# A change to a kernel

A Trainium2 kernel in Tile. Each change is traced through the code before it is run; then its result is given, and at the end why.

## The reference

~~~python
import math
import jax, jax.numpy as jnp
from jax import lax
import numpy as np
D_MODEL = 2048
BATCH = 1
SEQ = 512
DEPTH = 1
CHUNK = 64
Q_BLOCK = 128
HEAD_DIM = 128
D_MIX = D_MODEL
D_SB = D_MIX // 2
D_CH = D_MIX - D_SB
N_HEADS_SB = D_SB // HEAD_DIM
N_HEADS_CH = D_CH // HEAD_DIM
LEFT_CHUNKS = 8
BAND = LEFT_CHUNKS + 1
REL_CLIP = 256
N_REL = REL_CLIP + CHUNK
D_IN = 4 * D_SB + 4 * D_CH
NORM_EPS = 1e-6
NEG_BIG = -1e30
kernel_name = "hybrid_stickbreak_chunkband_trunk"
def rms_norm(x, g):
    xf = x.astype(jnp.float32)
    y = xf * lax.rsqrt(jnp.mean(xf * xf, axis=-1, keepdims=True) + NORM_EPS)
    return (y * g.astype(jnp.float32)).astype(x.dtype)
def split_heads(t, n_heads):
    b, s, _ = t.shape
    return t.reshape(b, s, n_heads, HEAD_DIM).transpose(0, 2, 1, 3)
def merge_heads(t):
    b, h, s, d = t.shape
    return t.transpose(0, 2, 1, 3).reshape(b, s, h * d)
def stick_breaking_attention(q, k, v):
    seq = q.shape[2]
    scale = q.shape[-1] ** -0.5
    outs = []
    for blk in range(seq // Q_BLOCK):
        t0 = blk * Q_BLOCK
        t1 = t0 + Q_BLOCK
        qb = q[:, :, t0:t1]
        kb = k[:, :, :t1]
        vb = v[:, :, :t1]
        z = jnp.einsum('bhtd,bhsd->bhts', qb, kb).astype(jnp.float32) * scale
        t_idx = jnp.arange(t0, t1)[:, None]
        s_idx = jnp.arange(t1)[None, :]
        causal = s_idx < t_idx
        log_stay = jnp.where(causal, jax.nn.log_sigmoid(-z), 0.0)
        after = lax.cumsum(log_stay, axis=3, reverse=True) - log_stay
        w = jnp.where(causal, jnp.exp(jax.nn.log_sigmoid(z) + after), 0.0)
        outs.append(jnp.einsum('bhts,bhsd->bhtd', w.astype(v.dtype), vb))
    return jnp.concatenate(outs, axis=2)
def chunk_band_attention(q, k, v, q_gain, k_gain, rel_table):
    b, h, seq, d = q.shape
    nc = seq // CHUNK
    q = rms_norm(q, q_gain)
    k = rms_norm(k, k_gain)
    qc = q.reshape(b, h, nc, CHUNK, d)
    pad = ((0, 0), (0, 0), (LEFT_CHUNKS * CHUNK, 0), (0, 0))
    kc = jnp.pad(k, pad).reshape(b, h, nc + LEFT_CHUNKS, CHUNK, d)
    vc = jnp.pad(v, pad).reshape(b, h, nc + LEFT_CHUNKS, CHUNK, d)
    band_idx = jnp.arange(nc)[:, None] + jnp.arange(BAND)[None, :]
    kband = kc[:, :, band_idx].reshape(b, h, nc, BAND * CHUNK, d)
    vband = vc[:, :, band_idx].reshape(b, h, nc, BAND * CHUNK, d)
    scores = jnp.einsum('bhcid,bhcpd->bhcip', qc, kband).astype(jnp.float32) * (d ** -0.5)
    i_pos = np.arange(CHUNK)[:, None]
    p_pos = np.arange(BAND * CHUNK)[None, :]
    dist = LEFT_CHUNKS * CHUNK + i_pos - p_pos
    rel_idx = np.clip(dist, -(CHUNK - 1), REL_CLIP) + (CHUNK - 1)
    bias = rel_table.astype(jnp.float32)[:, rel_idx]
    scores = scores + bias[None, :, None]
    valid = jnp.repeat(band_idx >= LEFT_CHUNKS, CHUNK, axis=1)
    scores = jnp.where(valid[None, None, :, None, :], scores, NEG_BIG)
    probs = jax.nn.softmax(scores, axis=-1)
    out = jnp.einsum('bhcip,bhcpd->bhcid', probs.astype(v.dtype), vband)
    return out.reshape(b, h, seq, d)
def setup_inputs(seed: int = 0) -> dict:
    key = jax.random.key(seed)
    ks = jax.random.split(key, 8)
    x = jax.random.normal(ks[0], (BATCH, SEQ, D_MODEL), jnp.float32)
    norm_g = 1.0 + 0.02 * jax.random.normal(ks[1], (DEPTH, D_MODEL), jnp.float32)
    w_in = jax.random.normal(ks[2], (DEPTH, D_MODEL, D_IN), jnp.float32) * D_MODEL ** -0.5
    q_norm_g = 1.0 + 0.02 * jax.random.normal(ks[3], (DEPTH, HEAD_DIM), jnp.float32)
    k_norm_g = 1.0 + 0.02 * jax.random.normal(ks[4], (DEPTH, HEAD_DIM), jnp.float32)
    rel_bias = 0.1 * jax.random.normal(ks[5], (DEPTH, N_HEADS_CH, N_REL), jnp.float32)
    w_out = jax.random.normal(ks[6], (DEPTH, D_MIX, D_MODEL), jnp.float32) * D_MIX ** -0.5
    return {"x": x, "norm_g": norm_g, "w_in": w_in, "q_norm_g": q_norm_g,
            "k_norm_g": k_norm_g, "rel_bias": rel_bias, "w_out": w_out}
def reference(x, norm_g, w_in, q_norm_g, k_norm_g, rel_bias, w_out):
    splits = np.cumsum([D_SB, D_SB, D_SB, D_SB, D_CH, D_CH, D_CH])
    for layer in range(DEPTH):
        h = rms_norm(x, norm_g[layer])
        proj = jnp.einsum('bsd,de->bse', h, w_in[layer])
        qa, ka, va, ga, qb, kb, vb, gb = jnp.split(proj, splits, axis=-1)
        ya = stick_breaking_attention(split_heads(qa, N_HEADS_SB),
                                      split_heads(ka, N_HEADS_SB),
                                      split_heads(va, N_HEADS_SB))
        yb = chunk_band_attention(split_heads(qb, N_HEADS_CH),
                                  split_heads(kb, N_HEADS_CH),
                                  split_heads(vb, N_HEADS_CH),
                                  q_norm_g[layer], k_norm_g[layer], rel_bias[layer])
        mixed = jnp.concatenate([merge_heads(ya) * jax.nn.silu(ga),
                                 merge_heads(yb) * jax.nn.silu(gb)], axis=-1)
        x = x + jnp.einsum('bse,ed->bsd', mixed, w_out[layer])
    return x
_drawn_inputs = setup_inputs
def setup_inputs(seed=0):
    import zlib
    import numpy as np
    out = dict(_drawn_inputs(seed))
    spreads = {}
    factors = {'norm_g': 6.422, 'q_norm_g': 8.0, 'k_norm_g': 8.0, 'rel_bias': 8.0}
    for name, (base, spread) in spreads.items():
        noise = np.random.default_rng([zlib.crc32(name.encode()), seed]).standard_normal(out[name].shape)
        drawn = base * np.exp(spread * noise) if base else spread * noise
        out[name] = __import__('jax').numpy.asarray(drawn.astype(out[name].dtype))
    for name, factor in factors.items():
        out[name] = (out[name] * factor).astype(out[name].dtype)
    return out
~~~

## The kernel

This version passes the check below. Parts that the changes do not touch are left out, as marked.

~~~python
import heapq
from contextlib import ExitStack
import concourse.bass as bass
import concourse.tile as tile
from concourse import mybir
from concourse._compat import with_exitstack
F32 = mybir.dt.float32
F32R = mybir.dt.float32r
BF16 = mybir.dt.bfloat16
AF = mybir.ActivationFunctionType
ALU = mybir.AluOpType
PSUM = bass.MemoryType.PSUM
P = 128
S = 512
D = 2048
NT = S // P
NK = D // P
HD = 128
NH = 8
NG = 8
REL_CLIP = 256
CHUNK = 64
EPS = 1e-6
NEG_BIG = -1e30
SCALE = HD ** -0.5
TABLES = "natural_log_exp_and_others"
H = 256
NP = 7
NU = 4 * NG
NR = 4
NJ = 8
WINOGRAD = (("A11", "B11", 0), ("A12", "B21", 1), ("s3", "T3", 2), ("A22", "T4", 7), ("s1", "T1", 3),
            ("s4", "B22", 6), ("s2", "T2", 4))
LAST = tuple(WINOGRAD[i] for i in (0, 1, 2, 6, 4, 5, 3))
FIRST = tuple(WINOGRAD[i] for i in (0, 1, 6, 2, 4, 3, 5))
PLAIN = (("A11", "B11", 1), ("A11", "B12", 6), ("A21", "B11", 7), ("A21", "B12", 5),
         ("A12", "B21", 1), ("A12", "B22", 6), ("A22", "B21", 7), ("A22", "B22", 5))
ALONE = {1: 0, 6: 1, 7: 2, 5: 3}
BOTH = (("A11", "B1", 1), ("A21", "B1", 7), ("A12", "B2", 1), ("A22", "B2", 7))
COVERS = dict(B1=("B11", "B12"), B2=("B21", "B22"))
TWO = {1: (1, 6), 7: (7, 5)}
TOKENS = dict(B11=0, B21=1, B22=2, T1=3, T3=4, T2=5, T4=6)
SLOT = dict(A11=0, A21=1, s3=1, A12=4, A22=5, s1=8, s2=9, s4=12)
PLAIN_STEPS = 8
SPARE = (5, 6, 7)
WARM = 8
@with_exitstack
def trunk_kernel(ctx: ExitStack, tc: tile.TileContext, xT, xn, wi, wqk, wo, ng, qg, kg, rel, out):
    nc = tc.nc
    cp = ctx.enter_context(tc.tile_pool(name="cp", bufs=1))
    wp = ctx.enter_context(tc.tile_pool(name="wp", bufs=1))
    ps = ctx.enter_context(tc.tile_pool(name="ps", bufs=1, space=PSUM))
    dp = ctx.enter_context(tc.tile_pool(name="dp", bufs=1, space=bass.MemoryType.DRAM))
    ctx.enter_context(tc.manual_schedule())
    act, dve, pe, sp, pool = nc.scalar, nc.vector, nc.tensor, nc.sync, nc.gpsimd
    def single(shape, name, dt=F32):
        return cp.tile(shape, dt, tag=name, name=name)
    def tmp(shape, tag, name, dt=F32, bufs=1):
        return wp.tile(shape, dt, tag=tag, name=name, bufs=bufs)
# ... lines 60 to 70 left out
    R = single([P, S], "R")
    banks = ps.tile([P, 8, S], F32, tag="banks", name="banks")
    halves = banks.rearrange("p a (b c) -> p (a b) c", c=H)
    mixd = [dp.tile([P, S], F32, tag=f"mixd{i}", name=f"mixd{i}") for i in range(2 * NG)]
    sp.dma_start(ng_t, ng)
    clock = [0.0]
    events, ready, waiting = [], dict(PE=[], DVE=[], ACT=[], POOL=[], SP=[]), []
    busy = dict.fromkeys(ready, 0.0)
    held = dict.fromkeys(ready, 0.0)
# ... lines 80 to 82 left out
    def later(t, fn):
        count[0] += 1
        heapq.heappush(events, (t, count[0], fn))
    class Op:
        def __init__(self, engine, cost, fn, due=None, lag=0.0, quick=False):
            self.engine, self.cost, self.fn, self.lag, self.quick = engine, cost, fn, lag, quick
            self.due = due if callable(due) else (lambda d=clock[0] + LATE if due is None else due: d)
            self.hold = False
    LATE = 5.0
    RATE, LANDING = 290e3, 2.4
    def DV(w, fn, due=None, n=1):
        return Op("DVE", (0.075 + 1.04e-3 * w) * n, fn, due)
    def AC(w, fn, due=None, n=1):
        return Op("ACT", (0.085 + 0.85e-3 * w) * n, fn, due)
    def STT(w, fn, due=None):
        return Op("DVE", 0.13 + 1.04e-3 * w, fn, due)
    def M(cost, fn):
        return Op("PE", cost, fn, 0.0)
    def G(cost, fn, due=None):
        return Op("POOL", cost, fn, due)
    def L_(nbytes, fn, due=None):
        return Op("SP", 0.47, fn, due, lag=nbytes)
    def advance(gen, rank):
        r = next(gen, None)
        if r is None:
            return
        if isinstance(r, Op):
            wait = 0.06 if r.engine != "PE" else 1.4 if position[0] < at_step[step_of[NU - 4, 0]] else 0.4
            later(clock[0] + wait, lambda: ready[r.engine].append((r, gen, rank, count[0])))
        else:
            waiting.append((rank, r, gen))
    def spawn(gen, rank=(0,)):
        advance(gen, rank)
    def issue(engine, op):
        op.fn()
        busy[engine] = clock[0] + op.cost
        if op.lag:
            dma_free[0] = max(dma_free[0], clock[0] + op.cost) + op.lag / RATE
            return busy[engine] if op.quick else dma_free[0] + LANDING
        return busy[engine] + (0.17 if engine == "PE" else 0.1)
    def schedule(next_product):
        while True:
            while True:
                go_on = False
                for w in sorted(waiting, key=lambda w: w[0]):
                    if w in waiting and w[1]():
                        waiting.remove(w)
                        advance(w[2], w[0])
                        go_on = True
                if not go_on:
                    break
            for e in ready:
                if busy[e] > clock[0] + 1e-9:
                    continue
                if ready[e]:
                    k = min(ready[e], key=lambda k: (k[0].due(), k[3]))
                    if clock[0] < held[e] - 1e-9 and k[0].due() > clock[0] + 1.5:
                        continue
                    ready[e].remove(k)
# ... lines 142 to 145 left out
                    if op.hold:
                        held[e] = busy[e] + 0.2
                        later(held[e], lambda: None)
                elif e == "PE":
                    op = next_product()
                    if op is not None:
                        later(issue(e, op), op.after)
                        later(busy[e], lambda: None)
            if not events:
                break
            clock[0] = events[0][0]
            while events and events[0][0] <= clock[0] + 1e-9:
                heapq.heappop(events)[2]()
    sequence = list(range(NU))
    sequence[-5:] = [NU - 4, NU - 3, NU - 5, NU - 2, NU - 1]
    steps_ = [(u, r) for u in sequence[2:] for r in range(NR)]
    steps_ = [(u, r) for r in range(NR) for u in range(2)] + steps_
    steps_ += [(NU + q, j) for q in range(4) for j in range(NJ)]
    NS = len(steps_)
    def chunk(u):
        g, kind = u // 4, u % 4
        return (16 if g % 2 else 0) + kind * 4 + g // 2
    def rows(n):
        u, r = steps_[n]
        if u < NU:
            return (wi[chunk(u), h + r // 2, :, r % 2 * 2:r % 2 * 2 + 2, :] for h in (0, 2))
        q, i, h = u - NU, r // 2, r % 2
        return (wo[2 * i + k, q, :, h, :].rearrange("p (a b) -> p a b", b=H) for k in (1, 0))
    program = []
    at_step = {}
    def put(n, a, names):
        at_step.setdefault(n, len(program))
        program.extend((n, x, a) for x in names)
    def plain(u, r):
        return u < 2 or u == NU and r < PLAIN_STEPS
    def alone(u):
        return plain(u, (NR if u < NU else NJ) - 1)
    for n, (u, r) in enumerate(steps_):
        names = (BOTH if u < NU else PLAIN) if plain(u, r) else LAST if r == (NR if u < NU else NJ) - 1 else FIRST if u > NU and r == 0 else WINOGRAD
        if n == 0:
            for kk in range(2):
                put(n, 0, [x + ((kk,),) for x in names])
        elif u < NU:
            put(n, 0, names)
        elif u == NU + 3 and r > NJ - 3:
            if r == NJ - 1:
                for a in range(2):
                    for x in LAST:
                        for n_ in (n - 1, n):
                            put(n_, a, (x,))
        elif r in (0, NJ - 1):
            for a in range(2):
                put(n, a, names)
        else:
            for x in names:
                for a in range(2):
                    put(n, a, (x,))
    at_part, last_use, last_half = {}, {}, {}
    def filled(x):
        return TWO[x[2]] if x[1] in COVERS else (x[2],)
    for k, (n, x, a) in enumerate(program):
        at_part.setdefault((n, SLOT[x[0]] // 8), k)
        last_use[n, SLOT[x[0]] // 8] = k
        for y in filled(x):
            last_half[steps_[n][0], a, y] = k
    having = [[n for n in range(NS) if (n, p_) in at_part] for p_ in range(2)]
    step_of = {s_: n for n, s_ in enumerate(steps_)}
    blocks = [1 if steps_[n][0] >= NU or len(x) > 3 else 2 for n, x, a in program]
    takes = [(0.71 if x[1] in COVERS else 0.37) * b_ for (n, x, a), b_ in zip(program, blocks)]
    begins = [0.0]
    for t_ in takes:
        begins.append(begins[-1] + t_)
    position = [0]
    def need(k, before=0.0):
        return lambda: clock[0] + begins[k] - begins[position[0]] - before
    wt_, whl = {}, {}
    def load(n, i, kk=None):
        if n not in wt_:
            wt_[n] = tmp([P, 14 * P], "wt", f"wt{n}", bufs=3)
        x = slice(0, 2) if kk is None else slice(kk, kk + 1)
        sp.dma_start(wt_[n][:, 2 * i * H:2 * (i + 1) * H].rearrange("p (a b) -> p a b", b=H)[:, x, :], list(rows(n))[i][:, x, :])
        if i and kk != 0:
            done.add(("loading", n))
    def some(x, first, *steps):
        v = x[:, first * P:(first + 1) * P]
        return bass.AP(tensor=v.tensor, offset=v.offset, ap=[v.ap[0]] + [[d * P, 2] for d in steps] + [[1, P]])
    def step_weights(n):
        yield lambda: n == 0 or ("loading", n - 1) in done
        yield lambda: n < 3 or ("split", n - 3, 0) in done and (("split", n - 3, 1) in done or (n - 3, 1) not in at_part)
        k = at_part[n, 0]
        if n < 2:
            for kk in range(2) if n == 0 else (None,):
                for i in range(2):
                    k_ = k + 2 * i + 4 * (kk or 0)
                    yield Op("SP", 0.47, lambda: load(n, i, kk), need(k_, 8), lag=P * (2048 if kk is None else 1024), quick=True)
                    spawn(landed_half(n, k_, i, kk), (0, n, i))
            return
        def both():
            for i in range(2):
                load(n, i)
        yield Op("SP", 0.94, both, need(k, 7), lag=P * 4096)
        if plain(*steps_[n]):
            yield from split(n, 0, k)
        else:
            yield from sums(n, k, at_part[n, 1])
    def landed_half(n, k, i, kk):
        at_ = dma_free[0] + LANDING
        later(at_, lambda: None)
        yield lambda: clock[0] >= at_ - 1e-9
        yield from split(n, 0, k, i, kk)
    def sums(n, k0, k1):
        t = wt_[n]
        yield DV(512, lambda: dve.tensor_tensor(out=some(t, 8, -7, 2), in0=some(t, 5, -5, 2), in1=some(t, 1, 0, 2), op=ALU.add),
                need(k0, 4))
        spawn(split(n, 0, k0), (0, n))
        yield DV(256, lambda: dve.tensor_tensor(out=some(t, 9, 2), in0=some(t, 8, 2), in1=some(t, 0, 2), op=ALU.add), need(k1, 4))
        yield DV(256, lambda: dve.tensor_tensor(out=some(t, 12, 1), in0=some(t, 9, 2), in1=some(t, 4, 2), op=ALU.add), need(k1, 3.5))
        yield from split(n, 1, k1)
    def split(n, part, k, piece=None, kk=None):
        w = (8 * P, 6 * P)[part]
        c = slice(0, w) if piece is None else slice(piece * w // 2, (piece + 1) * w // 2)
        if kk is not None:
            c = slice(c.start + kk * H, c.start + (kk + 1) * H)
        t = wt_[n][:, part * 8 * P + c.start:part * 8 * P + c.stop]
        i = having[part].index(n)
        yield lambda: ((i < 1 or ("hi", having[part][i - 1], part) in done)
                       and (i < 2 or position[0] > last_use[having[part][i - 2], part]))
        def hi():
            if (n, part) not in whl:
                whl[n, part] = [tmp([P, w], f"{x_}{part}", f"{x_}{part}_{n}", F32R, bufs=2) for x_ in ("wh", "wl")]
                done.add(("hi", n, part))
            act.copy(whl[n, part][0][:, c], t)
        yield AC(c.stop - c.start, hi, need(k, 2.6))
        h, l = whl[n, part]
        yield DV(c.stop - c.start, lambda: dve.tensor_tensor(out=l[:, c], in0=t, in1=h[:, c].bitcast(F32), op=ALU.subtract),
                 need(k, 0.5))
        for x in (2,) if part else (0, 1) if piece is None else (piece,):
            done.add(("w", n, x) if kk is None else ("w", n, x, kk))
        if part or all(("w", n, x) in done or all(("w", n, x, y) in done for y in range(2)) for x in range(2)):
            done.add(("split", n, part))
    def weights(n, name, kk=None):
        a, d = SLOT[name], 1 if name == "s4" else 2
        x = whl[n, a // 8]
        a %= 8
        if kk is None:
            return [some(v, a, d) for v in x]
        a = (a + kk * d) * P
        return [v[:, a:a + P] for v in x]
    XH, XL = {}, {}
    XB, xb_tiles = {}, {}
    STAGE = "cq", "ck", "cv", "cg"
    def xb(j):
        tag, i = ("v", j - 6) if j > 5 else (("wth", "wtl")[j // 3], j % 3)
        if tag not in xb_tiles:
            shape = dict(v=[P, 2, S]).get(tag, [P, 13, P])
            xb_tiles[tag] = tmp(shape, tag, f"xb{tag}", F32R)
        t = xb_tiles[tag].rearrange("p a b -> p (a b)")[:, i * S:(i + 1) * S]
        XB[j] = [t[:, :H], t[:, H:]]
        return XB[j]
    def activations(j, mixed):
        if mixed:
            g = j // 2 * 2
            yield lambda: (("store", g, j % 2) in done and ("store", g + 1, j % 2) in done
                           and position[0] > at_step[step_of[NU - 1, j // 2]] + 6)
            yield lambda: all(emptied(t_, NG - 1) for t_ in STAGE[:2]) if j % 2 == 0 else ("scores", 2 * NG - 1) in done
            k = at_step[step_of[NU, j]]
            kt, dt = at_step[step_of[NU + plain(NU, j), j]], 0
        else:
            k = at_step[step_of[0, j // 2]] + (len(BOTH) if j == 1 else 0)
            kt, dt = (at_step[step_of[0, j // 2 + 2]], 8) if j < 4 else (at_step[step_of[2, j // 2]], 0)
        lot = ("stage", j % 2 if mixed else j % 4)
        yield lambda: lot not in done
        done.add(lot)
        if mixed and j % 2:
            rt = tmp([P, 2, 4 * H], "qk", f"x{j}{mixed}")
            r, t = rt[:, 0, :], rt[:, 1, :]
        elif mixed:
            r, t = (tmp([P, 4 * H], t_, f"x{t_}{j}{mixed}") for t_ in STAGE[:2])
        else:
            r, t = tmp([P, 4 * H], STAGE[j % 4], f"x{j}"), None
        h = XH[j] = wp.tile([P, 7, H], F32R, tag=f"xh{j}", name=f"xh{j}", bufs=1)
        l = XL[j] = wp.tile([P, 7, H], F32R, tag=f"xl{j}", name=f"xl{j}", bufs=1)
        f = lambda x: x.rearrange("p a b -> p (a b)")
        a, b = (mixd[NJ + j], mixd[j]) if mixed else (xT[:, j, :], xT[:, j + NJ, :])
        queue, engine = (act, "ACT") if j == 0 and not mixed else (sp, "SP")
        first = lambda: queue.dma_start(r.rearrange("p (a b) -> p a b", b=H)[:, 0:4:3, :], a.rearrange("p (a b) -> p a b", b=H))
        second = lambda: queue.dma_start(r[:, H:3 * H], b)
        one = ("B11",), f(h[:, :1]), f(l[:, :1])
        spawn(raw(j, mixed, Op(engine, 0.47, first, need(k, 10), lag=P * 2048), r, k,
                  [(0, 1) + one] + ([(3, 4, ("B12",)) + ((f(h[:, 6:]), f(l[:, 6:])) if not mixed else (None, None))] if not mixed or plain(NU, j) else []), j, not mixed), (0, 0, j))
        spawn(raw(j, mixed, Op(engine, 0.47, second, need(k, 9), lag=P * 2048), r, k + (4 if mixed else 2),
                  [(1, 3, ("B21", "B22"), f(h[:, 1:3]), f(l[:, 1:3]))], j + NJ, not mixed), (0, 0, j))
        yield lambda: all(("scaled", j, i, mixed) in done for i in (j, j + NJ))
        if mixed:
            two = lambda x: x.rearrange("p (a b) -> p a b", b=H)
            yield DV(512, lambda: dve.tensor_tensor(out=two(t[:, :2 * H]), in0=r[:, None, 3 * H:].to_broadcast([P, 2, H]),
                                                   in1=two(r)[:, 0:3:2, :], op=ALU.subtract), need(kt, dt + 4))
            yield DV(256, lambda: dve.tensor_tensor(out=t[:, 2 * H:3 * H], in0=t[:, :H], in1=r[:, 2 * H:3 * H], op=ALU.subtract), need(kt, dt + 4))
            yield DV(256, lambda: dve.tensor_tensor(out=t[:, 3 * H:], in0=t[:, 2 * H:3 * H], in1=r[:, H:2 * H], op=ALU.add), need(kt, dt + 4))
        else:
# ... lines 346 to 348 left out
            shape = [P, 2, S] if tag == "v" else [P, 13, P]
            t = tmp(shape, tag, f"xt{j}").rearrange("p a b -> p (a b)")[:, :4 * H]
            q = lambda x, i: x[:, i * H:(i + 1) * H]
            g1, g2 = ng_t[:, j:j + 1], ng_t[:, j + NJ:j + NJ + 1]
# ... lines 353 to 356 left out
        if not mixed:
            spawn(released(j, lot), (0, 0, j))
            yield lambda: position[0] >= at_step[step_of[1, j // 2]] + len(BOTH)
        yield AC(1024, lambda: act.copy(f(h[:, 3:]), t), need(kt, dt + 2.6))
        yield DV(1024, lambda: dve.tensor_tensor(out=f(l[:, 3:]), in0=t, in1=f(h[:, 3:]).bitcast(F32), op=ALU.subtract), need(kt, dt + 0.5))
        done.update(("x", j, x, mixed) for x in ("T1", "T2", "T3", "T4"))
        if not mixed:
            done.remove(("sums", tag))
        names = ("B11", "B21") + (("B12",) if not mixed or plain(NU, j) else ())
        yield lambda: all(("x", j, x, mixed) in done for x in names)
        if mixed:
            done.remove(lot)
        done.add(("staged", j, mixed))
    def released(j, lot):
        yield lambda: all(("x", j, x, 0) in done for x in ("B11", "B12", "B21"))
        done.remove(lot)
        done.add(("released", j))
    def raw(j, mixed, load_, r, k, parts, channels, scaled):
        yield load_
        for x in parts:
            g_ = None
            if scaled:
                g_ = ng_t[:, channels:channels + 1]
                if x[2] == ("B12",):
                    s_ = r[:, 3 * H:]
                    if j:
                        yield AC(H, lambda: act.activation(s_, s_, AF.Copy, scale=g_), need(k, 3.5))
                    else:
                        yield DV(H, lambda: dve.tensor_scalar(out=s_, in0=s_, scalar1=g_, scalar2=None, op0=ALU.mult), need(k, 3.5))
                    done.add(("scaled", j, channels, mixed))
                    g_ = None
            spawn(raw_split(j, mixed, r, k, g_, *x), (0, 0, j))
        done.add(("scaled", j, channels, mixed))
    def raw_split(j, mixed, r, k, gain, x0, x1, names, h, l):
        if h is None:
            yield lambda: ("values", 2 * NG - 1) in done
            h, l = xb(j)
        s_ = r[:, x0 * H:x1 * H]
        if gain is None:
            yield AC((x1 - x0) * H, lambda: act.copy(h, s_), need(k, 2.6))
            yield DV((x1 - x0) * H, lambda: dve.tensor_tensor(out=l, in0=s_, in1=h.bitcast(F32), op=ALU.subtract), need(k, 0.5))
        else:
            yield AC((x1 - x0) * H, lambda: act.activation(h, s_, AF.Copy, scale=gain), need(k, 2.6))
            yield STT((x1 - x0) * H, lambda: dve.scalar_tensor_tensor(out=l, in0=s_, scalar=gain, in1=h.bitcast(F32), op0=ALU.mult,
                                                                    op1=ALU.subtract), need(k, 0.5))
        done.update(("x", j, x, mixed) for x in names)
    def three(o, lh, ll, rh, rl, start, stop, **kw):
        pe.matmul(o, lh, rh, start=start, stop=False, **kw)
        pe.matmul(o, lh, rl, start=False, stop=False, **kw)
        pe.matmul(o, ll, rh, start=False, stop=stop, **kw)
    def unit_banks(u, a):
        if alone(u):
            return ((0, 1), (2, 3))[u] if u < NU else ((4, 0), (1, 3))[a]
        if a:
            return 3, 5, 6, 7
        b = 4 * (sequence.index(u) - 1) if u < NU else 4
        return [(b + i) % 5 for i in range(4)]
    def place(u, a, half):
        b = unit_banks(u, a)
        half = ALONE[half] if alone(u) else half
        return b[half // 2] * 2 + half % 2
    next_use, in_bank = {}, {}
    for k in reversed(range(len(program))):
        n, x, a = program[k]
        u = steps_[n][0]
        b = place(u, a, x[2]) // 2
        if in_bank.get(b, (None, 0))[0] not in (None, (u, a)):
            next_use[u, a, b] = in_bank[b][1]
        elif b in in_bank and (in_bank[b][2] is not None):
            next_use[u, a, b] = in_bank[b][2]
        in_bank[b] = (u, a), k, next_use.get((u, a, b))
    begun = set()
    def product(k):
        n, (w, x, half, *some_), a = program[k]
        kks = some_[0] if some_ else (0, 1)
        u, r = steps_[n]
        h = place(u, a, half)
        o = halves[:, h, :]
        start = (u, a, h // 2) not in begun
        begun.add((u, a, h // 2))
        stop = last_half[u, a, half] == k
        if x in COVERS:
            o = banks[:, h // 2, :]
            s_ = dict(B1=slice(0, 7, 6), B2=slice(1, 3))[x]
            act_ = lambda j: (XH[j][:, s_, :], XL[j][:, s_, :])
        else:
            act_ = lambda j: XB[j] if x == "B12" else (XH[j][:, TOKENS[x], :], XL[j][:, TOKENS[x], :])
        if u < NU:
            for kk in kks:
                three(o, *weights(n, w, kk), *act_(2 * r + kk), start and kk == kks[0], stop and kk == 1, skip_group_check=True)
        else:
            t_ = slice(a * P, (a + 1) * P)
            h, l = act_(r)
            three(o, h[:, t_], l[:, t_], *weights(n, w), start, stop, skip_group_check=True)
    holder = {}
    combining = set()
    def next_product():
        k = position[0]
        if k == len(program):
            return
        n, (w, x, half, *some_), a = program[k]
        kks = some_[0] if some_ else (0, 1)
        u, r = steps_[n]
        out_ = u >= NU
        if ("w", n, SLOT[w] // 4 if SLOT[w] < 8 else 2, *(some_[0] if some_ else ())) not in done:
            return
        for j in ((r,) if out_ else [2 * r + kk for kk in kks]):
            if any(("x", j, y, int(out_)) not in done for y in COVERS.get(x, (x,))):
                return
        h = place(u, a, half)
        if out_ and h // 2 in SPARE and (owner or ("values", 2 * NG - 1) not in done):
            return
        if any(holder.get(y, (u, a)) != (u, a) for y in (h, h ^ 1)):
            return
        for y in filled(program[k][1]):
            holder[place(u, a, y)] = u, a
        position[0] += 1
        op = Op("PE", (0.70 if x in COVERS else 0.36) * blocks[k], lambda: product(k))
        def after():
            for y in filled(program[k][1]):
                if last_half[u, a, y] == k:
                    done.add(("product", u, y, a))
            if last_half[u, a, half] == k:
                if (u, a) not in combining:
                    combining.add((u, a))
                    spawn((copied if alone(u) else combine)(u, a), (0, 0))
        op.after = after
        return op
    def result(u, a):
        if u >= NU:
            tag = (("wth", "wtl"), ("cv", "cg"))[u % 2][a]
            yield lambda: ("co", tag) not in done and emptied("cg", NG - 1)
            done.add(("co", tag))
            t = tmp([P, 2, S], tag, f"co{u}_{a}")
            return [t.rearrange("p h (b f c) -> p h b f c", f=2, c=P)[:, :, :, f, :] for f in range(2)], t
        tag = ("cq", "ck", "cv", "cg")[u % 4]
        yield lambda: emptied(tag, u // 4 - 1)
        C[u // 4, u % 4] = t = tmp([P, 2, S], tag, f"c{u}")
        v = t.rearrange("p a (b c) -> p a b c", c=H)
        return [v[:, 0], v[:, 1]], t
    def view(u):
        if u < NU:
            return lambda x: x
        return lambda x: x.rearrange("p (b c) -> p b c", c=P) if len(x.shape) == 2 else x.rearrange("p a (b c) -> p a b c", c=P)
    def pair(u, a, x, y):
        i, j = place(u, a, x), place(u, a, y)
        return halves[:, i:j + 1:j - i, :]
    def copied(u, a):
        v = view(u)
        there = lambda *x: lambda: all(("product", u, y, a) in done for y in x)
        c, t = yield from result(u, a)
        for f, (x, y) in enumerate(((1, 6), (7, 5))):
            yield there(x, y)
            yield AC(512, lambda: act.copy(c[f], v(pair(u, a, x, y))), clock[0] + 1)
            for z in (x, y):
                del holder[place(u, a, z)]
        yield from finish(u, a, t)
    def finish(u, a, t):
        if u < NU:
            done.add(("unit", u))
            return
        rows_ = lambda h: slice((2 * h + a) * P, (2 * h + a + 1) * P)
        qs = slice((u - NU) * S, (u - NU + 1) * S)
        for h in range(2):
            spawn(residual(u, a, t, h, rows_(h), qs), (0, 0))
        yield lambda: all(("stored", u, a, h) in done for h in range(2))
        done.remove(("co", (("wth", "wtl"), ("cv", "cg"))[u % 2][a]))
    def combine(u, a):
        there = lambda *x: lambda: all(("product", u, y, a) in done for y in x)
        def soon(d, half=None):
            t = clock[0] + d
            k = None if half is None else next_use.get((u, a, place(u, a, half) // 2))
            if k is None:
                return t
            wanted = need(k, 1.0)
            return lambda: min(t, wanted())
        one = lambda x: halves[:, place(u, a, x), :]
        v = view(u)
        tag = "bias" if a else "U"
        def free(*names):
            for x in names:
                del holder[place(u, a, x)]
        def urgent(op):
            op.hold = u >= NU
            return op
        yield there(0, 1)
        yield lambda: ("U", tag) not in done
        done.add(("U", tag))
        x = []
        def first():
            x.append(tmp([P, S], tag, "U").rearrange("p (a b) -> p a b", b=H))
            act.copy(x[0], pair(u, a, 0, 1))
        yield AC(512, first, soon(1, 0))
        w = [v(x[0][:, i, :]) for i in range(2)]
        free(0, 1)
        yield there(4)
        c, t = yield from result(u, a)
        yield urgent(DV(256, lambda: dve.tensor_tensor(out=c[0][:, 1], in0=v(one(4)), in1=w[0], op=ALU.add), soon(1, 4)))
        free(4)
        final = u == NU + 3
        xf = [xres[a].rearrange("p h (b f c) -> p h b f c", f=2, c=P)[:, :, :, f, :] for f in range(2)] if final else None
        if final and a:
            spawn(apart(c, w, xf), (0, 0))
        else:
            yield urgent(DV(256, lambda: dve.tensor_tensor(out=c[0][:, 0], in0=w[0], in1=w[1], op=ALU.add), soon(1)))
        yield there(2, 3)
        sub_ = lambda o, i, j: dve.tensor_tensor(out=o, in0=i, in1=j, op=ALU.subtract)
        add_ = lambda o, i, j: dve.tensor_tensor(out=o, in0=i, in1=j, op=ALU.add)
        yield urgent(DV(512, lambda: sub_(v(x[0]), v(pair(u, a, 2, 3)), c[0][:, 1][:, None].to_broadcast(list(v(x[0]).shape))), soon(1, 2)))
        free(2)
        yield urgent(DV(256, lambda: add_(c[1][:, 1], v(one(3)), w[0]), soon(1, 3)))
        free(3)
        if u == NU and PLAIN_STEPS:
            yield there(5)
            yield urgent(DV(256, lambda: add_(c[1][:, 1], c[1][:, 1], v(one(5))), soon(1)))
            free(5)
        if final:
            where = lambda h: out[(2 * h + a) * P:(2 * h + a + 1) * P, (u - NU) * S:(u - NU + 1) * S]
            yield lambda: not a or "c11" in done
            def both_x():
                sub_(w[1], w[1], xf[0][:, 1])
                add_(w[0], w[0], xf[1][:, 0])
            def add_x():
                if not a:
                    add_(c[0][:, 0], c[0][:, 0], xf[0][:, 0])
                add_(c[1][:, 1], c[1][:, 1], xf[1][:, 1])
            yield urgent(DV(256, both_x, soon(0.5), n=2))
            yield urgent(DV(256, add_x, soon(0.8), n=2 - a))
        yield there(6)
        yield urgent(DV(256, lambda: sub_(c[0][:, 1], v(one(6)), w[1]), soon(0.5, 6)))
        free(6)
        if final:
            spawn(stored(lambda: sp.dma_start(where(1), t[:, 1, :])), (0, 0))
        yield there(7)
        yield urgent(DV(256, lambda: add_(c[1][:, 0], v(one(7)), w[0]), soon(0.2, 7)))
        free(7)
        done.remove(("U", tag))
        if final:
# ... lines 595 to 598 left out
    def apart(c, w, xf):
        yield G(0.75, lambda: pool.tensor_tensor(out=c[0][:, 0], in0=w[0], in1=w[1], op=ALU.add), clock[0])
        done.add("c11")
        yield G(0.75, lambda: pool.tensor_tensor(out=c[0][:, 0], in0=c[0][:, 0], in1=xf[0][:, 0], op=ALU.add), clock[0])
        done.add("c11 x")
    def stored(fn):
        yield L_(P * 2048, fn, clock[0])
    def residual(u, a, co, h, rows_, qs):
        op = G(1.2, lambda: pool.dma_start(co[:, h, :], xn_rows(rows_)[:, qs], accum_op=ALU.add))
        yield op
        later_ = clock[0] + 5.0
        later(later_, lambda: None)
        yield lambda: clock[0] >= later_ - 1e-9
        yield L_(P * 2048, lambda: sp.dma_start(out[rows_, qs], co[:, h, :]))
        done.add(("stored", u, a, h))
    def xn_rows(rows_):
        return xn[rows_.start // P]
    xres = {}
    def residual_load(a):
        tag = ("v", "qk")[a]
        yield lambda: position[0] >= at_step[step_of[NU + 1, 1]]
        def fn():
            xres[a] = t = tmp([P, 2, S], tag, f"xres{a}")
            for h in range(2):
                sp.dma_start(t[:, h, :], xn[2 * h + a][:, 3 * S:])
        yield Op("SP", 0.94, fn, None, lag=P * 4096)
        done.add(("xres", a))
    def emptied(tag, g):
        n = head(g, 1)
        k = ("cq", "ck", "cv", "cg").index(tag)
        if g < 0:
            return all(("released", j) in done for j in range(k, NJ, 4))
        if k == 0 and g % 2 and ("read", n, 2) not in done:
            return False
        return (("read", n, 0), ("read", n, 1), ("c_v", g), ("store", g, 1))[k] in done
# ... lines 634 to 639 left out
        def newton():
            dve.tensor_tensor(out=w, in0=y, in1=y, op=ALU.mult)
            dve.tensor_tensor(out=w, in0=w, in1=v, op=ALU.mult)
            dve.tensor_scalar(out=w, in0=w, scalar1=-0.5, scalar2=1.5, op0=ALU.mult, op1=ALU.add)
            dve.tensor_tensor(out=y, in0=y, in1=w, op=ALU.mult)
        yield DV(4, newton, n=5)
        done.remove("nwt")
    def x_stats():
        yield lambda: position[0] > 18
        for t in range(NT):
            for i in range(4):
                k, = yield from buffer("W")
                spawn(x_stat(t, i, k), (0, 1))
                yield lambda: ("stat", t, i, "load") in done
    def x_stat(t, i, k):
        x = []
        def fn():
            x.append(tmp([P, S], "W", "xs", bufs=3))
            sp.dma_start(x[0], xn[t][:, i * S:(i + 1) * S])
            done.add(("stat", t, i, "load"))
        yield L_(P * 2048, fn, 45.0 + 0.1 * (4 * t + i))
        x_, = x
        yield AC(512, lambda: act.activation(x_, x_, AF.Square, accum_out=ssx[:, t * 4 + i:t * 4 + i + 1]), 75.0)
        drop("W", k)
        done.add(("stat", t, i))
    def x_rstd():
        yield lambda: all(("stat", t, i) in done for t in range(NT) for i in range(4))
        def fn():
            dve.tensor_reduce(out=vx, in_=ssx.rearrange("p (a b) -> p a b", b=4), axis=mybir.AxisListType.X, op=ALU.add)
            dve.tensor_scalar(out=vx, in0=vx, scalar1=1.0 / D, scalar2=EPS, op0=ALU.mult, op1=ALU.add)
        yield DV(16, fn, 0.0, n=2)
# ... lines 671 to 681 left out
        def spread():
            for t in range(NT):
                s_ = slice(t * P, (t + 1) * P)
                pe.matmul(banks[:, i, s_], o, d[:, s_], start=True, stop=True)
# ... lines 686 to 691 left out
    C = {}
# ... lines 693 to 695 left out
    def take(who):
        yield lambda: len(owner) < len(SPARE)
        i = next(i for i in SPARE if i not in owner)
        owner[i] = who
        return i
    def give(i):
        del owner[i]
    def buffer(tag, n=1):
        ring, most = live[tag], dict(L=1, W=3)[tag]
        yield lambda: not any(ring[i] for i in range(len(ring) + n - most) if i >= 0)
        ring += [True] * n
        return [len(ring) - n + i for i in range(n)]
    def drop(tag, i):
        live[tag][i] = False
    def head(g, h):
        return 2 * g + h
    def qk_of(g, h):
        n = head(g, h)
        yield lambda: ("scores", n - 1) in done if n else ("unit", 1) in done
        if n not in qk:
            qk[n] = tmp([P, 4, S], "qk", f"qk{n}", F32R)
        return qk[n]
    def prep_a(g, kind, h):
        yield lambda: "R" in done and ("unit", 4 * g + kind) in done
        f = C[g, kind][:, h, :]
        if kind:
            yield DV(512, lambda: dve.tensor_tensor(out=f, in0=f, in1=R, op=ALU.mult))
        t = yield from qk_of(g, h)
        yield AC(512, lambda: act.copy(t[:, 2 * kind, :], f))
        yield DV(512, lambda: dve.tensor_tensor(out=t[:, 2 * kind + 1, :], in0=f, in1=t[:, 2 * kind, :].bitcast(F32), op=ALU.subtract))
        done.add(("read", head(g, h), kind))
        done.add(("prep", head(g, h), kind))
    def scores(z, n, b):
        w = P * (b + 1)
        m = max(256, w)
        t = qk[n]
        s_ = slice(b * P, (b + 1) * P)
        three(z[:, :m], t[:, 0, s_], t[:, 1, s_], t[:, 2, :m], t[:, 3, :m], True, True)
    def score(g, h):
        n = head(g, h)
        yield lambda: all(("prep", n, k) in done for k in range(2)) and (n == 0 or ("scores", n - 1) in done)
        for b in range(NT):
# ... lines 738 to 745 left out
            L = tmp([P, S], "L", "L")[:, :w] if g % 2 == 0 else None
            W = tmp([P, S], "W", "W", bufs=3)[:, :w]
# ... lines 748 to 751 left out
    def causal(x, fill):
        pool.affine_select(out=x, in_=x, compare_op=ALU.is_gt, fill=fill, base=0, pattern=[[-1, P]], channel_multiplier=1)
# ... lines 754 to 771 left out
    def causal_log(n, b, x):
        yield G(0.6, lambda: causal(x, 0.0))
        done.add(("log", n, b))
# ... lines 775 to 779 left out
    def prep_b(g, kind, h):
# ... lines 781 to 785 left out
        t_ = tmp([P, S], "L", "tm")
# ... lines 787 to 789 left out
        def turn_(src):
            for t in range(NT):
                pe.transpose(b[:, t * P:(t + 1) * P], src[:, t * P:(t + 1) * P], ident)
        yield M(0.5, lambda: turn_(f))
        def squares():
            for t in range(NT):
                act.activation(t_[:, t * P:(t + 1) * P], b[:, t * P:(t + 1) * P], AF.Square,
                               accum_out=ssq[:, kind, h, t:t + 1])
# ... lines 798 to 802 left out
        def norms():
            dve.tensor_tensor(out=v, in0=ssq[:, kind, h, :], in1=rstd2, op=ALU.mult)
            dve.tensor_scalar(out=v, in0=v, scalar1=1.0 / HD, scalar2=EPS, op0=ALU.mult, op1=ALU.add)
        yield DV(4, norms, n=3)
        yield from rsqrt(v, y, NT)
        yield DV(4, lambda: dve.tensor_tensor(out=y, in0=y, in1=rstd, op=ALU.mult))
        if kind == 0:
            drop("L", k)
            def both():
                dve.tensor_scalar(out=yn[:, h, :], in0=y, scalar1=-1.0, scalar2=None, op0=ALU.mult)
                dve.reciprocal(out=yi[:, h, :], in_=y)
# ... lines 814 to 816 left out
        def scaled():
            for t in range(NT):
                act.activation(t_[:, t * P:(t + 1) * P], b[:, t * P:(t + 1) * P], AF.Copy, scale=y[:, t:t + 1])
# ... lines 820 to 825 left out
    def heads(n, kind, d, x, scale):
        yield AC(512, lambda: act.activation(d[:, 2 * kind, :], x, AF.Copy, scale=scale))
        yield STT(512, lambda: dve.scalar_tensor_tensor(out=d[:, 2 * kind + 1, :], in0=x, scalar=scale, in1=d[:, 2 * kind, :].bitcast(F32),
                                                       op0=ALU.mult, op1=ALU.subtract))
        done.add(("prep", n, kind))
    def prep_q(g, h):
        n = head(g, h)
        yield lambda: "R" in done and ("unit", 4 * g) in done
        d = yield from qk_of(g, h)
        yield from heads(n, 0, d, C[g, 0][:, h, :], qgs)
        done.add(("read", n, 2))
    def load_bias(g, h):
        n = head(g, h)
        before = n - 1 if h else n - 3
        yield lambda: ("unit", 4 * g) in done and (before < 0 or ("soft", before) in done)
        b = tmp([P, S], "bias", "bias")
        row = rel[g // 2 * 2 + h]
        yield L_(P * 2048, lambda: sp.dma_start(b, bass.AP(tensor=row.tensor, offset=row.offset, ap=[[1, P], [1, S]])))
        yield G(0.4, lambda: pool.memset(b[0:CHUNK, 0:CHUNK], NEG_BIG))
        bias[n] = b
# ... lines 846 to 868 left out
        def fn():
            for j in range(b + 1):
                pe.transpose(t[:, j * P:(j + 1) * P], src[:, j * P:(j + 1) * P], ident)
# ... lines 872 to 876 left out
        blocks = slice(b, b + 3 * b + 1, 3)
# ... lines 878 to 881 left out
    def zeros(n):
        def fn():
            for t_ in wT[n]:
                pool.memset(t_[:, 11, :].bitcast(F32), 0.0)
        yield G(0.8, fn)
        done.add(("zeros", n))
# ... lines 888 to 894 left out
        def fn():
            for t in range(NT):
                pe.transpose(b[:, t * P:(t + 1) * P], f[:, t * P:(t + 1) * P], ident)
        yield M(0.5, fn)
        def scaled():
            for t in range(NT):
                act.activation(f[:, t * P:(t + 1) * P], b[:, t * P:(t + 1) * P], AF.Copy, scale=rstd[:, t:t + 1])
# ... lines 902 to 913 left out
        def fn():
            d = vv.pop(n)
            th, tl = wT.pop(n)
            for j in range(NT):
                b0 = min(j, NT - 2)
                a = 3 * j + b0
                m = NT - b0
                f = lambda x: x[:, a:a + m, :].rearrange("p a c -> p (a c)")
                js = slice(j * HD, (j + 1) * HD)
                three(y[:, b0 * P:], d[:, 0, js], d[:, 1, js], f(th), f(tl), j == 0, j == NT - 1)
# ... lines 924 to 941 left out
    def gates(g):
        yield lambda: "R" in done and ("unit", 4 * g + 3) in done
        f = C[g, 3]
        yield DV(1024, lambda: dve.tensor_tensor(out=f, in0=f, in1=R[:, None, :].to_broadcast([P, 2, S]), op=ALU.mult))
        def silu():
            act.activation(f, f, AF.Silu)
            act.preload_act_table_set(TABLES)
        yield Op("ACT", 3.7, silu)
        done.add(("gates", g))
# ... lines 951 to 957 left out
    def constants():
        yield Op("ACT", 1.28, lambda: act.preload_act_table_set(TABLES), -5.0)
        yield lambda: position[0] > 20
        def gains():
            sp.dma_start(qg_t, qg)
            sp.dma_start(kg_t, kg)
        yield Op("SP", 0.94, gains, 25.0)
        yield lambda: position[0] > 60
        yield DV(1, lambda: dve.tensor_scalar(out=qgs, in0=qg_t, scalar1=SCALE, scalar2=None, op0=ALU.mult), 40.0)
# ... lines 967 to 990 left out
    schedule(next_product)
    assert not waiting and position[0] == len(program), (position, [w[0] for w in waiting], owner, live)
def kernel(x, norm_g, w_in, q_norm_g, k_norm_g, rel_bias, w_out):
    import numpy as np
    import concourse.bacc as bacc
    from concourse.bass_utils import run_bass_kernel_spmd
    def a(v):
        return np.asarray(v)
# ... lines 999 to 1015 left out
    aps = {n: nc.dram_tensor(f"in_{n}", v.shape, mybir.dt.from_np(v.dtype), kind="ExternalInput").ap()
           for n, v in ins.items()}
    o = nc.dram_tensor("out", (S, D), F32, kind="ExternalOutput").ap()
# ... lines 1019 to 1023 left out
~~~

## The check

Each version is built for the chip and then run in the instruction-level simulator with its race detector on. The run must end, and the outputs must be finite and agree with the reference within bounds. A version can fail by a data race, a semaphore race, a deadlock, NaN or inf, wrong values, a read of memory that it has not written, or a refusal by the build. The simulator fills memory that was never written with NaN and refuses most reads of bytes that still belong to an earlier tile. Tile gives a tile its slot at its first write; tiles of one tag take their slots in the order in which the code first writes them, while other ready work may be reordered; a deadlock over slots is found when the kernel is built.

## Change 1, to the kernel above

~~~diff
--- before.py
+++ after.py
@@ -1,3 +1,4 @@
+STALL=[]
 import heapq
 from contextlib import ExitStack
 import concourse.bass as bass
@@ -114,6 +115,7 @@
     def spawn(gen, rank=(0,)):
         advance(gen, rank)
     def issue(engine, op):
+        if engine=='PE': STALL.append((clock[0], position[0], -op.cost))
         op.fn()
         busy[engine] = clock[0] + op.cost
         if op.lag:
@@ -201,12 +203,14 @@
                 for a in range(2):
                     put(n, a, (x,))
     at_part, last_use, last_half = {}, {}, {}
-    def filled(x):
-        return TWO[x[2]] if x[1] in COVERS else (x[2],)
+    def filled(u, x):
+        if x[1] in COVERS:
+            return TWO[x[2]]
+        return (4, 5) if x[0] == "s2" and not (u == NU and PLAIN_STEPS) else (x[2],)
     for k, (n, x, a) in enumerate(program):
         at_part.setdefault((n, SLOT[x[0]] // 8), k)
         last_use[n, SLOT[x[0]] // 8] = k
-        for y in filled(x):
+        for y in filled(steps_[n][0], x):
             last_half[steps_[n][0], a, y] = k
     having = [[n for n in range(NS) if (n, p_) in at_part] for p_ in range(2)]
     step_of = {s_: n for n, s_ in enumerate(steps_)}
@@ -272,11 +276,11 @@
                        and (i < 2 or position[0] > last_use[having[part][i - 2], part]))
         def hi():
             if (n, part) not in whl:
-                whl[n, part] = [tmp([P, w], f"{x_}{part}", f"{x_}{part}_{n}", F32R, bufs=2) for x_ in ("wh", "wl")]
+                whl[n, part] = tmp([P, 2, w], f"w{part}", f"w{part}_{n}", F32R, bufs=2)
                 done.add(("hi", n, part))
-            act.copy(whl[n, part][0][:, c], t)
+            act.copy(whl[n, part][:, 0, c], t)
         yield AC(c.stop - c.start, hi, need(k, 2.6))
-        h, l = whl[n, part]
+        h, l = whl[n, part][:, 0, :], whl[n, part][:, 1, :]
         yield DV(c.stop - c.start, lambda: dve.tensor_tensor(out=l[:, c], in0=t, in1=h[:, c].bitcast(F32), op=ALU.subtract),
                  need(k, 0.5))
         for x in (2,) if part else (0, 1) if piece is None else (piece,):
@@ -288,10 +292,11 @@
         x = whl[n, a // 8]
         a %= 8
         if kk is None:
-            return [some(v, a, d) for v in x]
+            v = x[:, :, a * P:(a + 1) * P]
+            return bass.AP(tensor=v.tensor, offset=v.offset, ap=list(v.ap[:2]) + [[d * P, 2], [1, P]])
         a = (a + kk * d) * P
-        return [v[:, a:a + P] for v in x]
-    XH, XL = {}, {}
+        return x[:, :, a:a + P]
+    X = {}
     XB, xb_tiles = {}, {}
     STAGE = "cq", "ck", "cv", "cg"
     def xb(j):
@@ -300,8 +305,8 @@
             shape = dict(v=[P, 2, S]).get(tag, [P, 13, P])
             xb_tiles[tag] = tmp(shape, tag, f"xb{tag}", F32R)
         t = xb_tiles[tag].rearrange("p a b -> p (a b)")[:, i * S:(i + 1) * S]
-        XB[j] = [t[:, :H], t[:, H:]]
-        return XB[j]
+        XB[j] = t.rearrange("p (a b) -> p a b", b=H)
+        return t[:, :H], t[:, H:]
     def activations(j, mixed):
         if mixed:
             g = j // 2 * 2
@@ -323,8 +328,8 @@
             r, t = (tmp([P, 4 * H], t_, f"x{t_}{j}{mixed}") for t_ in STAGE[:2])
         else:
             r, t = tmp([P, 4 * H], STAGE[j % 4], f"x{j}"), None
-        h = XH[j] = wp.tile([P, 7, H], F32R, tag=f"xh{j}", name=f"xh{j}", bufs=1)
-        l = XL[j] = wp.tile([P, 7, H], F32R, tag=f"xl{j}", name=f"xl{j}", bufs=1)
+        X[j] = wp.tile([P, 2, 7, H], F32R, tag=f"x{j}", name=f"x{j}", bufs=1)
+        h, l = X[j][:, 0], X[j][:, 1]
         f = lambda x: x.rearrange("p a b -> p (a b)")
         a, b = (mixd[NJ + j], mixd[j]) if mixed else (xT[:, j, :], xT[:, j + NJ, :])
         queue, engine = (act, "ACT") if j == 0 and not mixed else (sp, "SP")
@@ -438,42 +443,49 @@
         if x in COVERS:
             o = banks[:, h // 2, :]
             s_ = dict(B1=slice(0, 7, 6), B2=slice(1, 3))[x]
-            act_ = lambda j: (XH[j][:, s_, :], XL[j][:, s_, :])
+            act_ = lambda j: X[j][:, :, s_, :]
         else:
-            act_ = lambda j: XB[j] if x == "B12" else (XH[j][:, TOKENS[x], :], XL[j][:, TOKENS[x], :])
-        if u < NU:
-            for kk in kks:
-                three(o, *weights(n, w, kk), *act_(2 * r + kk), start and kk == kks[0], stop and kk == 1, skip_group_check=True)
-        else:
-            t_ = slice(a * P, (a + 1) * P)
-            h, l = act_(r)
-            three(o, h[:, t_], l[:, t_], *weights(n, w), start, stop, skip_group_check=True)
+            act_ = lambda j: XB[j] if x == "B12" else X[j][:, :, TOKENS[x], :]
+        some_columns = x not in COVERS and len(filled(u, program[k][1])) > 1
+        for kk in kks if u < NU else (None,):
+            l_, m_ = weights(n, w, kk), act_(2 * r + kk if u < NU else r)
+            if u >= NU:
+                l_, m_ = m_[:, :, a * P:(a + 1) * P], l_
+            first, last = start and kk in (None, kks[0]), stop and kk != 0
+            if some_columns:
+                both = banks[:, h // 2, :]
+                both = both.rearrange("p (a b) -> p a b", a=2) if u < NU else both.rearrange("p (a b c) -> p a b c", a=2, c=P)
+                pe.matmul(both, l_[:, 0], m_, start=first, stop=last, skip_group_check=True)
+                pe.matmul(o if u < NU else o.rearrange("p (a b) -> p a b", b=P), l_[:, 1], m_[:, 0], start=False, stop=last, skip_group_check=True)
+            else:
+                three(o, l_[:, 0], l_[:, 1], m_[:, 0], m_[:, 1], first, last, skip_group_check=True)
     holder = {}
     combining = set()
     def next_product():
         k = position[0]
         if k == len(program):
-            return
+            STALL.append((clock[0], position[0], 1)); return
         n, (w, x, half, *some_), a = program[k]
         kks = some_[0] if some_ else (0, 1)
         u, r = steps_[n]
         out_ = u >= NU
         if ("w", n, SLOT[w] // 4 if SLOT[w] < 8 else 2, *(some_[0] if some_ else ())) not in done:
-            return
+            STALL.append((clock[0], position[0], 2)); return
         for j in ((r,) if out_ else [2 * r + kk for kk in kks]):
             if any(("x", j, y, int(out_)) not in done for y in COVERS.get(x, (x,))):
-                return
+                STALL.append((clock[0], position[0], 3)); return
         h = place(u, a, half)
         if out_ and h // 2 in SPARE and (owner or ("values", 2 * NG - 1) not in done):
-            return
+            STALL.append((clock[0], position[0], 4)); return
         if any(holder.get(y, (u, a)) != (u, a) for y in (h, h ^ 1)):
-            return
-        for y in filled(program[k][1]):
+            STALL.append((clock[0], position[0], 5)); return
+        for y in filled(u, program[k][1]):
             holder[place(u, a, y)] = u, a
         position[0] += 1
-        op = Op("PE", (0.70 if x in COVERS else 0.36) * blocks[k], lambda: product(k))
+        two = len(filled(u, program[k][1])) > 1
+        op = Op("PE", (0.69 if x in COVERS else 0.347 if two else 0.36) * blocks[k], lambda: product(k))
         def after():
-            for y in filled(program[k][1]):
+            for y in filled(u, program[k][1]):
                 if last_half[u, a, y] == k:
                     done.add(("product", u, y, a))
             if last_half[u, a, half] == k:
@@ -514,7 +526,7 @@
     def finish(u, a, t):
         if u < NU:
             done.add(("unit", u))
-            return
+            STALL.append((clock[0], position[0], 6)); return
         rows_ = lambda h: slice((2 * h + a) * P, (2 * h + a + 1) * P)
         qs = slice((u - NU) * S, (u - NU + 1) * S)
         for h in range(2):
@@ -553,6 +565,9 @@
         c, t = yield from result(u, a)
         yield urgent(DV(256, lambda: dve.tensor_tensor(out=c[0][:, 1], in0=v(one(4)), in1=w[0], op=ALU.add), soon(1, 4)))
         free(4)
+        if not (u == NU and PLAIN_STEPS):
+            yield urgent(DV(256, lambda: dve.tensor_tensor(out=c[0][:, 1], in0=v(one(5)), in1=c[0][:, 1], op=ALU.add), soon(1, 5)))
+            free(5)
         final = u == NU + 3
         xf = [xres[a].rearrange("p h (b f c) -> p h b f c", f=2, c=P)[:, :, :, f, :] for f in range(2)] if final else None
         if final and a:
~~~

### Trace

1. The diff, hunk by hunk.
- `STALL=[]` and its appends: host-side bookkeeping, no instruction.
- `filled(u, x)`: product `s2` now fills halves 4 and 5, except in unit `NU` = 32; `last_half` follows.
- `split`: tags `wh*`/`wl*` merge into one tile `[P, 2, w]`, tag `w{part}`, `bufs=2`.
- `weights`: returns one access pattern with a high/low axis.
- `xb`: `XB[j]` becomes a `[P, 2, H]` view.
- `activations`: `xh{j}`/`xl{j}` merge into `X[j]`, `[P, 2, 7, H]`.
- `product`: new indexing; `s2` uses two matmuls, the first over a whole PSUM bank.
- `next_product`: `holder` takes halves 4 and 5; the scheduling costs change.
- `finish`: the same return, plus an append.
- `combine`: one more VectorE add of half 5, then `free(5)`.

2. Space and slots. Tag `w0` holds 2×1024×4 = 8192 B per buffer, as `wh0` plus `wl0` did. Tag `w1` holds 2×768×4 = 6144 B. `x{j}` holds 2×7×256×4 = 14336 B, the sum of the two earlier tiles. The totals are equal. Reuse of a weight slot is gated by `position[0] > last_use[having[part][i - 2], part]`, so all readers of the tile two back are emitted before the first write, `act.copy(whl[n, part][:, 0, c], t)`. The allocation sits inside `hi`, directly before that write, and `split` first waits for `("hi", having[part][i - 1], part)` in `done`, so each tag is first written in step order.

3. `weights` indices. With `kk` given: `A22` has slot 5, d = 2, so kk = 1 gives columns 896 to 1024 of 1024. `s2` has slot 9, part 1, a = 1: columns 128 to 256 and 384 to 512 of 768. `s4` has a = 4, d = 1: up to column 768. With `kk` None the pattern is `[partition, [w, 2], [d*P, 2], [1, P]]`, shape `[P, 2, 2, 128]`. Its `[:, 0]` then equals the former `some(v, a, d)` of the high part. Every later step stays within the row of 2w elements. The Trainium skill, "SBUF — State Buffer", states that later dims step along the same partition, which is the intended reading here. The writers are the copy into `[:, 0, c]` and the subtract into `l[:, c]`, both ahead of `done.add(("w", n, x))`.

4. Activation views. `h, l = X[j][:, 0], X[j][:, 1]` are each `[P, 7, H]` and contiguous, so `f(h[:, 3:])` still merges into 1024 columns. For `B1`, `X[j][:, :, slice(0, 7, 6), :]` is `[P, 2, 2, 256]`, and `m_[:, 0]` is the former `XH[j][:, s_, :]`. For `B12`, `XB[j][:, 0]` is `t[:, :H]`, written by `raw_split` through the values that `xb` returns. In the output units `m_[:, :, a * P:(a + 1) * P]` is `[P, 2, 128]`, the stationary pair. The argument order `three(o, lh, ll, rh, rl, ...)` matches. `first` is `start and kk in (None, kks[0])`: for kks = (0, 1) it is true only at kk = 0, and for step 0 with kks = (1,) `start` is already false.

5. Which bank does `s2` write? `place(u, a, 4)` is `b[2]*2`, and half 5 is `b[2]*2 + 1`, the same bank. For u = 2, b = 4 and the banks are 4, 0, 1, 2, so halves 4 and 5 are bank 1. For u = 33, a = 1 the banks are 3, 5, 6, 7, giving bank 6. The halves used by `WINOGRAD` are 0, 1, 2, 7, 3, 6, 4, so half 5 was free in non-plain steps. Only `PLAIN` writes 5; with `PLAIN_STEPS = 8` and `NJ = 8` all steps of unit 32 are plain, `alone(32)` holds, and `filled` excludes that unit anyway. Units 0 and 1 run `BOTH`, with no `s2`.

6. The arithmetic. For u < NU, `pe.matmul(both, l_[:, 0], m_, ...)` has moving `[P, 2, 256]` and output `[P, 2, 256]`: half 4 gets lh·rh, half 5 gets lh·rl. The second matmul adds ll·rh into `o`, half 4. The sum of both halves is the three-term product. For u ≥ NU the moving operand is `[P, 2, 2, 128]` (high/low, block, column) and `both` is "p (a b c)" with a = 2, c = 128, b = 2, so the high weights land in half 4 and the low in half 5 in the same column order. The output is 512 fp32 columns, exactly one bank; a 512-wide F32R matmul has the size of the `COVERS` products. The output-unit form has three free dims, which the four-dimensional operand encoding described on the SBUF page can hold.

7. Written-bits. Is half 5 accumulated onto stale data? `start = (u, a, h // 2) not in begun` is true at the first `s2` of the unit, because only `s2` touches that bank. Unit 2: r = 0, kk = 0 starts and overwrites 512 columns; the second matmul adds; kk = 1 and r = 1, 2, 3 add. The Trainium skill, "PSUM — Partial Sum Buffer", states that the first-matmul flag clears the bits of the whole bank and that a write sets them on its columns. Nothing else clears that bank during the unit. In unit 35 the interleaved steps 6 and 7 also carry `start=False`.

8. The `stop` flag now sits on both matmuls of the last trip, so the second accumulates after a stop. The PSUM page states that the last-matmul flag has no effect on the bits, and both calls pass `skip_group_check=True`. `last` is true for kk = 1 or None when `last_half[u, a, 4] == k`.

9. `combine`. After `there(4)`, the first add writes `c[0][:, 1]` = half 4 + `w[0]`; the new add makes it half 5 + that value. `after` marks products 4 and 5 at the same k, so `there(4)` covers half 5. The consumer `sub_(v(x[0]), ..., c[0][:, 1]...)` is emitted later in the same generator, and the read-after-write is tracked on the tile. The new add has one PSUM input and one SBUF input, in place, on all 128 partitions, with the shapes of the add before it. Its neighbour `c[0][:, 0] = w[0] + w[1]` touches other columns; `apart` on GpSimd reads only SBUF.

10. Can the next user of the bank overwrite half 5 early? After `free(4)` the holder of half 5 remains, and `any(holder.get(y, (u, a)) != (u, a) for y in (h, h ^ 1))` blocks the next unit until `free(5)`, which runs after the add is emitted. `free(5)` finds its key, set by `for y in filled(u, ...)`. The older `free(5)` branch needs u == NU, the opposite condition. For u < NU the banks are modulo 5, apart from `SPARE`. In output units bank 6 needs `owner` empty and the last values done. The add waits on no later product, so no cycle forms. The tail of `combine`, the user of bank `i` in `x_rstd`, and part of `schedule` are left out.

11. Timing. The changed costs move the emission order only; the printed buffer reuses are gated by `done`, `holder` and `position`, and the semaphores are generated by Tile from tile accesses.

12. Weighing. No printed line gives a certain fault. The riskiest new access is the whole-bank write `pe.matmul(both, ...)` with half 5 read later; it is closed by `start=first` on that matmul and by the `(h, h ^ 1)` holder test. The residual risks are a refusal of the three-dim moving operand or of the doubled stop, and an ordering shift in the parts left out. The version is expected to pass.

Verdict before the run: it passes the check (chance of passing: 80 in 100).

### Result

The version gave wrong values.

~~~text
output 0 (1, 512, 2048): relative error 4.342e-01 (under 2e-2 is asked for); farthest at (0, 169, 1561): 272.818115234375 for -35.682003021240234
~~~

## Trying a fix

The message puts the farthest element at row 169, column 1561: output unit 35, `a` = 1, and inside it `c[0][:, 0]`, which `apart` computes on GpSimd from `w[0]` and `w[1]`. Both are views of `x[0]`, and the 512-column `sub_(v(x[0]), ...)` overwrites that tile in place. Nothing but time put the read first. The new add of half 5 delays `spawn(apart(c, w, xf), (0, 0))`, so product 3 can already be done; both operations then become ready 0.06 later, and `schedule` visits DVE before POOL. The overwrite is emitted first, and GpSimd faithfully adds the new contents. The later "c11" test guards only `both_x`. A repair can require "c11" before `sub_`; spawning earlier would again rely on timing.

~~~diff
--- before.py
+++ after.py
@@ -576,4 +576,5 @@
             yield urgent(DV(256, lambda: dve.tensor_tensor(out=c[0][:, 0], in0=w[0], in1=w[1], op=ALU.add), soon(1)))
         yield there(2, 3)
+        yield lambda: not (final and a) or "c11" in done
         sub_ = lambda o, i, j: dve.tensor_tensor(out=o, in0=i, in1=j, op=ALU.subtract)
         add_ = lambda o, i, j: dve.tensor_tensor(out=o, in0=i, in1=j, op=ALU.add)
~~~

The read in `apart` is now emitted before `x[0]` is overwritten, and Tile orders the overwrite behind it. The GpSimd operation waits on neither product 2 nor 3, so the gate adds no cycle and no space. Other units keep their order, since they add `w[0] + w[1]` in the same generator. What remains is a shift of emission order in left-out lines, or a smaller error hidden under this one; both seem unlikely. Chance of passing: 91 in 100.

The patched version passed the check.

The pass confirms that requiring "c11" before `sub_` restores correct values with the whole change kept; the patched version was not run on a chip. The patch cures the fault, since the order no longer rests on costs. It gives up no overlap that a right order allows, since `sub_` must wait for that GpSimd read in any case, and it makes the later test redundant. That later "c11" test also holds back `add_x`, though of the two only `both_x` writes what `apart` reads.

## Why change 1 failed

Tile orders accesses to a tile as the code emits them, so a read of `w` emitted after its overwrite gets the new contents, in an ordered way and with no race to report. Before the change timing alone protected the read: by hand count from the last `s2` issue, with idle engines, `apart` was ready at about 1.09 and `sub_` at 1.31. A chip would compute the same wrong sums.

The trace in hindsight. Step 9 reached the place and closed it on the wrong question: "`apart` on GpSimd reads only SBUF". It checked the operand's memory, not who overwrites `w` next. The printed `spawn(apart(c, w, xf), (0, 0))` runs beside a generator whose next op writes `v(x[0])`, and in the failing version `"c11" in done` is tested only two ops later.

Step 11 is false: "the printed buffer reuses are gated by `done`, `holder` and `position`". This reuse of `x[0]` had no such gate until the patched version added one, so "move the emission order only" was the fault itself. Adding the printed costs, 0.06 + 0.341 + 0.1 for each of the two adds now ahead of the spawn (about 1.00, formerly 0.50 for one) against 0.72 for the two `s1` products, and reading the key order of `ready`, would have shown the swap.

Step 12 therefore ranked the wrong access, and it looked for an ordering shift only "in the parts left out", while the lines that swapped are printed. The byte, index and bank counts of steps 2, 3 and 5 recount correctly. Step 5's "Only `PLAIN` writes 5" is false, since `BOTH` also fills half 5 through `TWO`; this did no harm, because units 0 and 1 run no `s2`.

To carry over. When an op is added to a generator of a host-side scheduler ahead of a `spawn`, list the buffers that the spawned reader shares with the parent's next write, and look for a flag tested before that write. Without one, recount both ready times and the tie order of the engines.
